# A change to a kernel

A Trainium2 kernel in Tile. Each change is traced through the code before it is run; then its result is given, and at the end why.

## The inputs

From the reference program:

~~~python
D_MODEL = 2048
BATCH = 1
SEQ = 256
DEPTH = 1
DEC_BATCH = 8
DEC_SEQ = 1
PAST_LEN = 2048
PAGE_SIZE = 128
D_MIX = D_MODEL
D_A = D_MIX // 2
D_B = D_MIX - D_A
H_A = 4
DK = D_A // H_A
DV = D_A // H_A
G_B = 8
CONV_W = 3
D_FF = 5504
CHUNK = 64
GATE_CAP = 15.0
EPS = 1e-6
D_IN_TOT = 4 * D_A + 2 * H_A + 3 * D_B
kernel_name = "hymba_mlstm_shortconv_macaron_step"
_drawn_inputs = setup_inputs
def setup_inputs(seed: int = 0) -> dict:
    key = jax.random.key(seed)
    ks = iter(jax.random.split(key, 32))
    f32 = jnp.float32
    def nrm(shape, scale):
        return jax.random.normal(next(ks), shape, f32) * scale
    def gain(shape):
        return 1.0 + nrm(shape, 0.05)
    b_in = jax.random.normal(next(ks), (DEPTH, H_A), f32) * 0.1
    b_fg = 3.0 + jax.random.normal(next(ks), (DEPTH, H_A), f32) * 0.1
    return {
        "x_prompt": nrm((BATCH, SEQ, D_MODEL), 1.0),
        "x_sample": nrm((DEC_BATCH, DEC_SEQ, D_MODEL), 1.0),
        "state_mlstm_C": nrm((DEPTH, DEC_BATCH, H_A, DK, DV), 0.1),
        "state_mlstm_n": nrm((DEPTH, DEC_BATCH, H_A, DK), 0.1),
        "state_mlstm_m": nrm((DEPTH, DEC_BATCH, H_A), 1.0),
        "state_conv": nrm((DEPTH, DEC_BATCH, CONV_W - 1, D_B), 1.0),
        "norm_ffn1": gain((DEPTH, D_MODEL)),
        "ffn1_gate": nrm((DEPTH, D_MODEL, D_FF), D_MODEL ** -0.5),
        "ffn1_up": nrm((DEPTH, D_MODEL, D_FF), D_MODEL ** -0.5),
        "ffn1_down": nrm((DEPTH, D_FF, D_MODEL), D_FF ** -0.5),
        "norm_mix": gain((DEPTH, D_MODEL)),
        "w_in": nrm((DEPTH, D_MODEL, D_IN_TOT), D_MODEL ** -0.5),
        "b_gates": jnp.concatenate([b_in, b_fg], axis=-1),
        "conv_w": nrm((DEPTH, CONV_W, D_B), CONV_W ** -0.5),
        "conv_b": nrm((DEPTH, D_B), 0.02),
        "norm_mlstm": gain((DEPTH, D_A)),
        "norm_conv": gain((DEPTH, D_B)),
        "w_out": nrm((DEPTH, D_MIX, D_MODEL), D_MIX ** -0.5),
        "norm_ffn2": gain((DEPTH, D_MODEL)),
        "ffn2_gate": nrm((DEPTH, D_MODEL, D_FF), D_MODEL ** -0.5),
        "ffn2_up": nrm((DEPTH, D_MODEL, D_FF), D_MODEL ** -0.5),
        "ffn2_down": nrm((DEPTH, D_FF, D_MODEL), D_FF ** -0.5),
        "norm_final": gain((D_MODEL,)),
    }
def setup_inputs(seed=0):
    import zlib
    import numpy as np
    out = dict(_drawn_inputs(seed))
    spreads = {}
    factors = {'conv_b': 4.82, 'norm_mlstm': 3.775, 'norm_ffn2': 3.65}
    for name, (base, spread) in spreads.items():
        noise = np.random.default_rng([zlib.crc32(name.encode()), seed]).standard_normal(out[name].shape)
        drawn = base * np.exp(spread * noise) if base else spread * noise
        out[name] = __import__('jax').numpy.asarray(drawn.astype(out[name].dtype))
    for name, factor in factors.items():
        out[name] = (out[name] * factor).astype(out[name].dtype)
    return out
~~~

## The kernel

This version passes the check below. Parts that the changes do not touch are left out, as marked.

~~~python
from contextlib import ExitStack
import concourse.bass as bass
import concourse.tile as tile
from concourse import mybir
from concourse.masks import make_identity
from concourse._compat import with_exitstack
F32 = mybir.dt.float32
F32R = mybir.dt.float32r
AF = mybir.ActivationFunctionType
ALU = mybir.AluOpType
D = 2048
KB = D // 128
SEQ = 256
NS = 8
T = SEQ + NS
DFF = 5504
NFB = DFF // 128
HALVES = (range(0, 22), range(22, NFB))
DA = 1024
NH = 4
HD = 256
EPS = 1e-6
CAP = 15.0
RS = {n: (2.0 * n) ** (-1.0 / 3.0) for n in (D, HD, 128)}
WK = 8
AHEAD = 3
WARM = 8
FIRST = [(0, 1), (1, 1)] + [(k, 2) for k in range(2, KB, 2)]
V_N1, V_MIX, V_N2, V_FIN = 0, 16, 32, 48
V_ML, V_NC, V_CB, V_CW = 64, 72, 80, 88
NV = 112
Q, K, V, O, GB, GC, XC = (8 * i for i in range(7))
def head_blocks(hd):
    return [p + 2 * hd + i for p in (Q, K, V) for i in range(2)]
def conv_blocks(cb):
    return [GC + cb, XC + cb, GB + cb]
MIX_ORDER = "h0 c0 c1 h1 c2 c3 h2 c4 c5 h3 c6 c7 o0 o1 o2 o3 o4 o5 o6 o7".split()
def mix_blocks(item):
    n = int(item[1])
    return {"h": head_blocks, "c": conv_blocks, "o": lambda ob: [O + ob]}[item[0]](n)
def weight_plan(a):
    plan = []
    def add(key, src, n, m=128):
        parts = -(-n // WK)
        cut = [n * i // parts for i in range(parts + 1)]
        for k0, k1 in zip(cut, cut[1:]):
            plan.append((key, src[:, k0:k1, :], k1 - k0, m, False))
    def ffn(layer, first):
        gu, d = a[f"w{layer}gu"], a[f"w{layer}d"]
        for half, blocks in enumerate(HALVES):
            for j in blocks:
                if j >= first:
                    add((layer, "g", j), gu[j, 0], KB)
                    add((layer, "u", j), gu[j, 1], KB)
            for db in range(KB):
                b0, b1 = blocks[0], blocks[-1] + 1
                add((layer, "d", half, db), d[db][:, b0:b1, :], b1 - b0)
    four = a["w1gu"][0:2].rearrange("j g p k m -> p (j g) k m")
    for k0, n in FIRST:
        plan.append(("four", four[:, :, k0 : k0 + n, :], 4 * n, 128, True))
    ffn("1", 2)
    add("gates", a["wg"], KB, 64)
    for item in MIX_ORDER:
        for b in mix_blocks(item):
            add(("in", b), a["win"][b], KB)
    for db in range(KB):
        add(("out", db), a["wout"][db], KB)
    ffn("2", 0)
    return plan
@with_exitstack
def hymba_step(ctx: ExitStack, tc: tile.TileContext, a: dict):
    nc = tc.nc
    PSUM = bass.MemoryType.PSUM
    const = ctx.enter_context(tc.tile_pool(name="const", bufs=1))
    hpool = ctx.enter_context(tc.tile_pool(name="hpool", bufs=1))
    xpool = ctx.enter_context(tc.tile_pool(name="xpool", bufs=1))
    wpool = ctx.enter_context(tc.tile_pool(name="wpool", bufs=3))
    tmp = ctx.enter_context(tc.tile_pool(name="tmp", bufs=2))
    psum = ctx.enter_context(tc.tile_pool(name="psum", bufs=4, space=PSUM))
    vecs = const.tile([128, NV], F32, name="vecs")
    h = []
    hpair = []
    for kb in range(0, KB, 2):
        t = hpool.tile([128, 2, T], F32, name=f"h{kb}", tag=f"h{kb}")
        hpair.append(t)
        h += [t[:, 0, :], t[:, 1, :]]
    bg = const.tile([64, 1], F32, name="bg")
    nc.gpsimd.dma_start(bg, a["bg"])
    ctx.enter_context(tc.manual_schedule())
    nc.scalar.dma_start(h[0], a["xt"][:, 0, :])
    nc.scalar.dma_start(vecs, a["vecs"])
    ones = const.tile([128, 128], F32, name="ones")
    nc.vector.memset(ones, 1.0)
    warm = const.tile([128, 1], F32, name="warm")
    nc.vector.memset(warm, 0.0)
    nc.scalar.copy(warm, warm)
    for _ in range(WARM):
        idle = psum.tile([128, 512], F32, tag="ps", name="idle", bufs=8)
        nc.tensor.matmul(idle[:, :128], ones, ones, start=True, stop=True)
    zeros = const.tile([128, SEQ], F32, name="zeros")
    nc.vector.memset(zeros, 0.0)
    eps = {}
    for n, s in RS.items():
        eps[n] = const.tile([128, 1], F32, name=f"eps{n}")
        nc.vector.memset(eps[n], EPS / (s * s))
    ident = const.tile([128, 128], F32, name="ident")
    make_identity(nc, ident)
    plan = weight_plan(a)
    ready = []
    def fetch():
        if not plan:
            return
        key, src, n, m, four = plan.pop(0)
        raw = wpool.tile([128, WK, 128], F32, tag="wraw", name="wraw", bufs=4)[:, :n, :m]
        dst = raw.rearrange("p (f k) m -> p f k m", f=4) if four else raw
        nc.sync.dma_start(dst, src)
        hi = wpool.tile([128, WK, 128], F32R, tag="whi", name="whi", bufs=AHEAD + 1)
        nc.scalar.copy(hi[:, :n, :m], raw)
        lo = wpool.tile([128, WK, 128], F32R, tag="wlo", name="wlo", bufs=AHEAD + 1)
        nc.vector.tensor_tensor(
            lo[:, :n, :m], raw, hi[:, :n, :m].bitcast(F32), op=ALU.subtract
        )
        ready.append((key, hi, lo, n))
    seq, agenda = [0], {}
    def at(delta, fn, *args):
        agenda.setdefault(int(seq[0]) + delta, []).append((fn, args))
    def tick(step=None):
        if step is None:
            seq[0] = int(seq[0]) + 1
        else:
            seq[0] += step
        for fn, args in agenda.pop(seq[0], []):
            fn(*args)
    def bank():
        return psum.tile([128, 512], F32, tag="ps", name="ps", bufs=8)
    def three(ps, wh, wl, xk, first, last):
        nc.tensor.matmul(ps, wh, xk[:, 0, :], start=first, stop=False)
        nc.tensor.matmul(ps, wh, xk[:, 1, :], start=False, stop=False)
        nc.tensor.matmul(ps, wl, xk[:, 0, :], start=False, stop=last)
    def product(key, x, order, m=128):
        tick()
        ps = bank()[:m, :T]
        k, half = 0, 0.5
        while k < len(order):
            while plan and len(ready) < AHEAD:
                fetch()
            got, hi, lo, n = ready.pop(0)
            assert got == key, (got, key)
            for i in range(n):
                three(
                    ps, hi[:, i, :m], lo[:, i, :m], x[order[k]], k == 0, k == len(order) - 1
                )
                k += 1
            fetch()
            tick(half)
            half = 0
        return ps
    def products4(x, ahead):
        ps = [bank()[:, :T] for _ in range(4)]
        ahead(FIRST[0])
        fetch()
        for g, (k0, n) in enumerate(FIRST):
            if g + 1 < len(FIRST):
                ahead(FIRST[g + 1])
                fetch()
            else:
                while len(ready) < AHEAD + 1:
                    fetch()
            _, hi, lo, _ = ready.pop(0)
            for k in range(n):
                for j in range(4):
                    three(
                        ps[j], hi[:, n * j + k, :], lo[:, n * j + k, :], x[k0 + k],
                        k0 + k == 0, k0 + k == KB - 1,
                    )
        return ps
    def t264(tag, bufs=2, p=128):
        return tmp.tile([p, T], F32, tag=tag, name=tag, bufs=bufs)
    def split(dst, src, gain=None):
        if gain is None:
            nc.scalar.copy(dst[:, 0, :], src)
            nc.vector.tensor_tensor(
                dst[:, 1, :], src, dst[:, 0, :].bitcast(F32), op=ALU.subtract
            )
        else:
            nc.scalar.activation(dst[:, 0, :], src, AF.Copy, scale=gain)
            nc.vector.scalar_tensor_tensor(
                dst[:, 1, :], src, gain, dst[:, 0, :].bitcast(F32),
                op0=ALU.mult, op1=ALU.subtract,
            )
    def rsqrt(out, ssum, n, later=False):
        s = RS[n]
        y = t264("rs_y", 1)
        w = ssum.shape[-1]
        nc.scalar.activation(
            y[:, :w], ssum, AF.Abs_reciprocal_sqrt, bias=eps[n], scale=1.0 / (n * s * s)
        )
        def newton():
            q = t264("rs_q", 1)
            nc.vector.scalar_tensor_tensor(
                q[:, :w], y[:, :w], -1.0, y[:, :w], op0=ALU.mult, op1=ALU.mult
            )
            nc.vector.scalar_tensor_tensor(
                q[:, :w], ssum, n * EPS, q[:, :w], op0=ALU.add, op1=ALU.mult
            )
            nc.vector.scalar_tensor_tensor(
                out, q[:, :w], 3.0 * n * s * s, y[:, :w], op0=ALU.add, op1=ALU.mult
            )
        if later:
            return newton
        newton()
    def column_sums(*src):
        ps = bank()[:, : src[0].shape[-1]]
        for i, s in enumerate(src):
            nc.tensor.matmul(ps, ones, s, start=(i == 0), stop=(i == len(src) - 1))
        return ps
    class Norm:
        def __init__(self, tag, col):
            self.tag, self.col, self.x, self.acc = tag, col, [None] * KB, None
        def block(self, kb, by_act=False):
            self.cut(kb)
            self.square(kb, by_act)
        def cut(self, kb):
            x = xpool.tile([128, 2, T], F32R, tag=f"x{kb}", name=f"x{self.tag}{kb}")
            split(x, h[kb], vecs[:, self.col + kb : self.col + kb + 1])
            self.x[kb] = x
            return x
        def square(self, kb, by_act=False):
            new = self.acc is None
            sq = t264("acc", 1) if new else t264("sq")
            if by_act:
                nc.scalar.activation(sq, h[kb], AF.Square)
            else:
                nc.gpsimd.tensor_tensor(sq, h[kb], h[kb], op=ALU.mult)
            if new:
                self.acc = sq
            else:
                nc.gpsimd.tensor_tensor(self.acc, self.acc, sq, op=ALU.add)
        def finish(self, *rest):
            self.r = t264("rstd", 1)
            rsqrt(self.r, column_sums(self.acc, *rest), D)
    def ffn(layer, norm, done, start=None):
        with tc.tile_pool(name=f"act_{norm.tag}", bufs=1) as apool:
            first = True
            for half, blocks in enumerate(HALVES):
                act = {}
                for i, j in enumerate(blocks):
                    if start is not None and j < 2:
                        if j == 0:
                            ps4 = start()
                        pg, pu = ps4[2 * j : 2 * j + 2]
                    else:
                        pg = product((layer, "g", j), norm.x, range(KB))
                        pu = None
                    if first:
                        norm.finish()
                        first = False
                    zg = t264("ta")
                    nc.vector.tensor_tensor(zg, pg, norm.r, op=ALU.mult)
                    sg = t264("tb")
                    nc.scalar.activation(sg, zg, AF.Silu)
                    if pu is None:
                        pu = product((layer, "u", j), norm.x, range(KB))
                    zu = t264("tc")
                    nc.vector.tensor_tensor(zu, pu, norm.r, op=ALU.mult)
                    nc.vector.tensor_tensor(zu, zu, sg, op=ALU.mult)
                    t = apool.tile([128, 2, T], F32R, tag=f"a{i}", name=f"a{i}")
                    split(t, zu)
                    act[j] = t
                for db in range(KB):
                    ps = product((layer, "d", half, db), act, list(blocks))
                    nc.vector.scalar_tensor_tensor(
                        h[db], ps, 0.5, h[db], op0=ALU.mult, op1=ALU.add
                    )
                    if half == 1:
                        done(db)
    n1 = Norm("1", V_N1)
    def ahead(part):
        k0, n = part
        if k0:
            nc.sync.dma_start(
                hpair[k0 // 2][:, k0 % 2 : k0 % 2 + n, :], a["xt"][:, k0 : k0 + n, :]
            )
        for kb in range(k0, k0 + n):
            n1.block(kb, kb % 2 == 0)
    nm = Norm("m", V_MIX)
    ffn("1", n1, nm.block, lambda: products4(n1.x, ahead))
    n2 = Norm("2", V_N2)
    mix(tc, a, nm, n2, h, dict(
        const=const, tmp=tmp, psum=psum, ident=ident, ones=ones, zeros=zeros, vecs=vecs, bg=bg,
        product=product, split=split, rsqrt=rsqrt, column_sums=column_sums, t264=t264,
        bank=bank, at=at, tick=tick,
    ))
    nf = Norm("f", V_FIN)
    def done(kb):
        gain = vecs[:, V_FIN + kb : V_FIN + kb + 1]
        if kb < KB - 1:
            nf.square(kb)
            nc.scalar.activation(h[kb], h[kb], AF.Copy, scale=gain)
        else:
            sq = t264("sq")
            nc.vector.tensor_tensor(sq, h[kb], h[kb], op=ALU.mult)
            nf.finish(sq)
            nc.scalar.activation(h[kb], h[kb], AF.Copy, scale=gain)
    ffn("2", n2, done)
    for kb in range(KB):
        nc.vector.tensor_tensor(h[kb], h[kb], nf.r, op=ALU.mult)
        if kb < 2:
            nc.sync.dma_start(a["yt"][:, kb, :], h[kb])
        elif kb % 2:
            nc.sync.dma_start(a["yt"][:, kb - 1 : kb + 1, :], hpair[kb // 2])
def mix(tc, a, nm, n2, h, e):
    nc = tc.nc
    const, tmp, psum, vecs, zeros, ones = (
        e["const"], e["tmp"], e["psum"], e["vecs"], e["zeros"], e["ones"])
    ident, bg = e["ident"], e["bg"]
    product, split, rsqrt, column_sums, t264 = (
        e["product"], e["split"], e["rsqrt"], e["column_sums"], e["t264"])
    bank, at, tick = e["bank"], e["at"], e["tick"]
    all_k = range(KB)
    def project(b, out=None, tag="ta"):
        ps = product(("in", b), nm.x, all_k)
        z = out if out is not None else t264(tag)
        nc.vector.tensor_tensor(z, ps, nm.r, op=ALU.mult)
        return z
    outer = ExitStack()
    keep = outer.enter_context(tc.tile_pool(name="keep", bufs=1))
    x3 = [None] * 16
    for cb in range(8):
        x3[8 + cb] = keep.tile([128, 2, T], F32R, tag=f"yb{cb}", name=f"yb{cb}")
    ha = [keep.tile([128, 2, T], F32, tag=f"ha{i}", name=f"ha{i}") for i in range(NH)]
    inner = ExitStack()
    mp = inner.enter_context(tc.tile_pool(name="mixp", bufs=1))
    psg = product("gates", nm.x, all_k, m=64)
    nm.finish()
    zg = t264("ta", p=64)
    nc.vector.tensor_tensor(zg, psg, nm.r[:64], op=ALU.mult)
    bg15 = const.tile([64, 1], F32, name="bg15")
    nc.vector.tensor_scalar_mul(bg15, bg, 1.0 / CAP)
    gl = mp.tile([64, T], F32, name="gl")
    la, lb, lc = (t264(tag, p=64) for tag in ("tb", "tc", "yc"))
    f = slice(32, 64)
    rows = mp.tile([8, 2 * HD + 2], F32, tag="r", name="rows")
    rows = rows[:4, : 2 * SEQ].rearrange("p (j t) -> p j t", j=2)
    drows = tc.dram_tile([4, 2, SEQ], F32, name="drows")
    icol = mp.tile([128, 2, 4], F32, name="icol")
    sm = mp.tile([8, 6, 4], F32, name="sm")
    mi, ms, si, wi, em, rd = (sm[:, i, :] for i in range(6))
    m0 = mp.tile([8, 4], F32, name="m0")
    nc.gpsimd.dma_start(m0, a["m0"])
    buf = mp.tile([128, 8, NS, 2], F32, name="buf")
    nc.gpsimd.dma_start(buf, a["conv0"])
    cvp = mp.tile([128, 8, 2], F32, name="cvp")
    cvs = mp.tile([128, 8, NS, 2], F32, name="cvs")
    def gates_cap():
        nc.scalar.activation(zg, zg, AF.Tanh, bias=bg15, scale=1.0 / CAP)
        nc.vector.tensor_scalar_mul(gl, zg, CAP)
        nc.scalar.activation(la[f], gl[f], AF.Abs)
        nc.scalar.activation(la[f], la[f], AF.Exp, scale=-1.0)
    def gates_log():
        nc.vector.tensor_scalar_add(lb[f], la[f], 2.0)
        nc.vector.reciprocal(lb[f], lb[f])
        nc.vector.tensor_tensor(la[f], la[f], lb[f], op=ALU.mult)
        nc.vector.tensor_tensor(lb[f], la[f], la[f], op=ALU.mult)
        nc.vector.tensor_scalar_mul(lc[f], lb[f], 1.0 / 15.0)
    def gates_series():
        for n in (13, 11, 9, 7, 5, 3):
            nc.vector.scalar_tensor_tensor(
                lc[f], lc[f], 1.0 / n, lb[f], op0=ALU.add, op1=ALU.mult
            )
    def gates_rows():
        nc.vector.scalar_tensor_tensor(lc[f], lc[f], 1.0, la[f], op0=ALU.add, op1=ALU.mult)
        nc.vector.tensor_scalar_min(lb[f], gl[f], 0.0)
        nc.vector.scalar_tensor_tensor(gl[f], lc[f], -2.0, lb[f], op0=ALU.mult, op1=ALU.add)
        nc.vector.tensor_copy(rows[:, 0, :], gl[32:36, :SEQ])
        nc.vector.tensor_tensor_scan(
            rows[:, 1, :], rows[:, 0, :], gl[0:4, :SEQ], 0.0, op0=ALU.add, op1=ALU.max
        )
        nc.gpsimd.dma_start(drows, rows)
        nc.gpsimd.dma_start(a["m_p"], rows[:, 1, SEQ - 1 : SEQ])
    def gates_by_token():
        pst = bank()
# ... lines 383 to 390 left out
        gs = mp.tile([8, 64], F32, name="gs")
# ... lines 392 to 397 left out
        nc.scalar.activation(em, ms, AF.Exp, scale=-1.0)
# ... lines 399 to 401 left out
    class Head:
        def __init__(self, hd):
            self.hd = hd
            self.n = mp.tile([8, HD], F32, tag="n", name="n")
# ... lines 406 to 412 left out
            for n, b in enumerate(head_blocks(hd)):
                t = mp.tile([128, T], F32, tag=f"qkv{n}", name="qkv", bufs=2)
# ... lines 415 to 437 left out
        def load_decays(self):
            self.bc = mp.tile([128, 2, SEQ], F32, tag="bc", name="bc", bufs=1)
            nc.gpsimd.dma_start(self.bc, drows[self.hd].partition_broadcast(128))
        def mask_log_f(self):
            self.ex = []
            for sb in range(2):
                w = SEQ - 128 * sb
                x = mp.tile([128, w], F32, tag=f"ex{sb}", name="ex", bufs=2)
                nc.gpsimd.affine_select(
                    x, self.bc[:, 0, 128 * sb :], pattern=[[1, w]], compare_op=ALU.is_gt,
                    fill=0.0, base=0, channel_multiplier=-1,
                )
                self.ex.append(x)
        def decays(self):
            for sb, x in enumerate(self.ex):
                w = SEQ - 128 * sb
                nc.vector.tensor_tensor_scan(
                    x, x, zeros[:, :w], icol[:, sb, self.hd : self.hd + 1],
                    op0=ALU.add, op1=ALU.add,
                )
                nc.vector.tensor_tensor(x, x, self.bc[:, 1, 128 * sb :], op=ALU.subtract)
        def decays_exp(self):
            for x in self.ex:
                nc.scalar.activation(x, x, AF.Exp)
            self.emb = mp.tile([128, SEQ], F32, tag="emb", name="emb", bufs=2)
            nc.scalar.activation(self.emb, self.bc[:, 1, :], AF.Exp, scale=-1.0)
        def mask_decays(self):
            for sb, x in enumerate(self.ex):
                nc.gpsimd.affine_select(
                    x, x, pattern=[[1, SEQ - 128 * sb]], compare_op=ALU.is_ge,
                    fill=0.0, base=0, channel_multiplier=-1,
                )
        def scores(self):
            self.ps = ps = bank()
            for sb in range(2):
                w = SEQ - 128 * sb
                for i in range(2):
                    nc.tensor.matmul(
                        ps[:, 256 * sb : 256 * sb + w],
                        self.k[i][:, 128 * sb : 128 * sb + 128], self.q[i][:, 128 * sb : SEQ],
                        start=(i == 0), stop=(i == 1),
                    )
        def weigh(self):
            self.p = []
            for sb in range(2):
                w = SEQ - 128 * sb
                t = mp.tile([128, w], F32, tag=f"p{sb}", name="p")
                nc.vector.scalar_tensor_tensor(
                    t, self.ps[:, 256 * sb : 256 * sb + w], 1.0 / 16.0, self.ex[sb],
                    op0=ALU.mult, op1=ALU.mult,
                )
                self.p.append(t)
        def by_token(self):
            self.pk, self.pv = pk, pv = bank(), bank()
            for sb in range(2):
                for i in range(2):
                    c = slice(256 * sb + 128 * i, 256 * sb + 128 * i + 128)
                    s = slice(128 * sb, 128 * sb + 128)
                    nc.tensor.transpose(pk[:, c], self.k[i][:, s], ident)
                    nc.tensor.transpose(pv[:, c], self.v[i][:, s], ident)
        def keys_values(self):
            pk, pv = self.pk, self.pv
            self.vt = vt = mp.tile([128, 2, HD + 1], F32, tag="vt", name="vt")
            nc.gpsimd.memset(vt[:, :, HD : HD + 1], 1.0)
            self.kt = kt = mp.tile([128, 2, HD], F32, tag="kt", name="kt")
            for sb in range(2):
                w = SEQ - 128 * sb
                nc.vector.tensor_scalar(
                    kt[:, sb, :], pk[:, 256 * sb : 256 * sb + 256],
                    self.ex[sb][:, w - 1 : w], 1.0 / 16.0, op0=ALU.mult, op1=ALU.mult,
                )
            nc.scalar.copy(vt[:, :, :HD], pv.rearrange("p (s c) -> p s c", s=2))
# ... lines 510 to 522 left out
        def size(self):
            self.den = mp.tile([128, SEQ], F32, tag="den", name="den")
            nc.scalar.activation(self.den, self.pd[:, :SEQ], AF.Abs)
        def invert(self):
            nc.vector.tensor_tensor(self.den, self.den, self.emb, op=ALU.max)
            nc.vector.reciprocal(self.den, self.den)
        def divide(self):
            for eb in range(2):
                nc.vector.tensor_tensor(
                    ha[self.hd][:, eb, :SEQ], self.pn[:, 256 * eb : 256 * eb + 256], self.den,
                    op=ALU.mult,
                )
        def state(self):
            self.pc = []
            for db in range(2):
                pc = bank()
                self.pc.append(pc)
                for sb in range(2):
                    nc.tensor.matmul(
                        pc[:, : HD + 1], self.kt[:, sb, 128 * db : 128 * db + 128],
                        self.vt[:, sb, :], start=(sb == 0), stop=(sb == 1),
                    )
        def keep_state(self):
            co = mp.tile([128, 2, HD + 1], F32, tag="co", name="co")
            for db, pc in enumerate(self.pc):
                nc.scalar.copy(co[:, db, :], pc[:, : HD + 1])
            nc.gpsimd.dma_start(a["c_p"][:, self.hd], co)
        def samples(self):
            self.pq = pq = bank()
            for i in range(2):
                nc.tensor.transpose(
                    pq[:8, 128 * i : 128 * i + 128], self.q[i][:, SEQ:T], ident
                )
                nc.tensor.transpose(
                    pq[:8, 256 + 128 * i : 384 + 128 * i], self.k[i][:, SEQ:T], ident
                )
        def sample_vectors(self):
            hd, pq = self.hd, self.pq
            self.vs = vs = mp.tile([128, 2, NS], F32, tag="vs", name="vs", bufs=2)
            for i in range(2):
                nc.gpsimd.tensor_copy(vs[:, i, :], self.v[i][:, SEQ:T])
            r = mp.tile([8, 2 * HD + 2], F32, tag="r", name="r")
# ... lines 565 to 573 left out
            junk = mp.tile([128, HD], F32, tag="jk", name="jk")[:8]
# ... lines 575 to 586 left out
        def sample_state(self, n):
            c = mp.tile([128, 2, 2, HD], F32, tag="cs", name="cs", bufs=3)
            nc.gpsimd.dma_start(
                c, a["c0"][2 * n : 2 * n + 2, self.hd].rearrange("b p e d -> p b e d")
            )
            self.c.append(c)
        def sample_rows(self, n):
            rb = mp.tile([128, 2, 2 * HD + 2], F32, tag="rb", name="rb", bufs=3)
            nc.gpsimd.dma_start(rb, self.dr[2 * n : 2 * n + 2].partition_broadcast(128))
            self.rb.append(rb)
        def sample_update(self, n):
            rb, c = self.rb[n], self.c[n]
            for b in range(2):
                wk = rb[:, b, HD : 2 * HD]
                vk = mp.tile([128, HD], F32, tag="vk", name="vk", bufs=2)
# ... lines 602 to 608 left out
                for eb, add in enumerate((vk, wk)):
                    nc.gpsimd.tensor_tensor(c[:, b, eb], c[:, b, eb], add, op=ALU.add)
        def sample_output(self, n):
            rb, c = self.rb[n], self.c[n]
            nc.gpsimd.dma_start(
                a["c_s"][2 * n : 2 * n + 2, self.hd].rearrange("b p e d -> p b e d"), c
            )
            num = mp.tile([128, 2, 2], F32, tag="num", name="num", bufs=2)
            jk = mp.tile([128, HD], F32, tag="jk", name="jk", bufs=1)
# ... lines 618 to 623 left out
            for eb in range(2):
                nc.vector.tensor_tensor(
                    ha[self.hd][:, eb, SEQ + 2 * n : SEQ + 2 * n + 2], num[:, eb, :],
                    rb[:, :, 2 * HD + 1], op=ALU.mult,
                )
        def squares(self):
            x = ha[self.hd]
            self.sq, sq1 = t264("rs"), t264("rs_q", 1)
            for i, t in enumerate((self.sq, sq1)):
                nc.gpsimd.tensor_tensor(t, x[:, i, :], x[:, i, :], op=ALU.mult)
            nc.gpsimd.tensor_tensor(self.sq, self.sq, sq1, op=ALU.add)
        def norm(self):
            self.rs = t264("rs")
            self.newton = rsqrt(self.rs, column_sums(self.sq), HD, later=True)
        def scale(self):
            self.newton()
            x, rs = ha[self.hd], self.rs
            for i in range(2):
                nc.vector.tensor_tensor(x[:, i, :], x[:, i, :], rs, op=ALU.mult)
    class Conv:
        def __init__(self, cb):
            self.cb = cb
            self.zc = project(GC + cb, tag="ta")
            self.zx = project(XC + cb, tag="tb")
            at(1, self.inputs)
            at(1.5, self.first_tap)
            at(2, self.other_taps)
            at(3, self.gated)
            at(3.5, self.square)
            at(4, self.sums)
            at(4.5, self.scale)
            at(5, self.high)
            at(5.5, self.low)
            self.zb = project(GB + cb, tag="tc")
        def inputs(self):
            cb, zc, zx = self.cb, self.zc, self.zx
            self.u = u = mp.tile([128, SEQ + 2 + 3 * NS], F32, tag="u", name="u", bufs=2)
            us = u[:, SEQ + 2 :].rearrange("p (b j) -> p b j", j=3)
            nc.gpsimd.memset(u[:, 0:2], 0.0)
            nc.vector.tensor_tensor(u[:, 2 : SEQ + 2], zc[:, :SEQ], zx[:, :SEQ], op=ALU.mult)
            nc.gpsimd.tensor_copy(us[:, :, 0:2], buf[:, cb])
            nc.vector.tensor_tensor(us[:, :, 2], zc[:, SEQ:], zx[:, SEQ:], op=ALU.mult)
            nc.gpsimd.tensor_copy(cvp[:, cb, :], u[:, SEQ : SEQ + 2])
            nc.gpsimd.tensor_copy(cvs[:, cb], us[:, :, 1:3])
            self.y = y = t264("yc")
            self.taps = (
                (y[:, :SEQ], lambda j: u[:, j : j + SEQ]),
                (y[:, SEQ:], lambda j: us[:, :, j]),
            )
        def col(self, j):
            return vecs[:, V_CW + 8 * j + self.cb : V_CW + 8 * j + self.cb + 1]
        def first_tap(self):
            bias = vecs[:, V_CB + self.cb : V_CB + self.cb + 1]
            for dst, tap in self.taps:
                nc.scalar.activation(dst, tap(0), AF.Identity, bias=bias, scale=self.col(0))
        def other_taps(self):
            for dst, tap in self.taps:
                for j in (1, 2):
                    nc.vector.scalar_tensor_tensor(
                        dst, tap(j), self.col(j), dst, op0=ALU.mult, op1=ALU.add
                    )
        def gated(self):
            y = self.y
            nc.vector.tensor_tensor(y, y, self.zb, op=ALU.mult)
        def square(self):
            self.sq = t264("sq")
            nc.scalar.activation(self.sq, self.y, AF.Square)
        def sums(self):
            self.rs = t264("rs")
            self.newton = rsqrt(self.rs, column_sums(self.sq), 128, later=True)
        def scale(self):
            self.newton()
            col = vecs[:, V_NC + self.cb : V_NC + self.cb + 1]
            nc.vector.scalar_tensor_tensor(
                self.y, self.y, col, self.rs, op0=ALU.mult, op1=ALU.mult
            )
        def high(self):
            nc.scalar.copy(x3[8 + self.cb][:, 0, :], self.y)
        def low(self):
            t = x3[8 + self.cb]
            nc.vector.tensor_tensor(
                t[:, 1, :], self.y, t[:, 0, :].bitcast(F32), op=ALU.subtract
            )
    def gate(ob):
        zo = project(O + ob, tag="ta")
        so = t264("tb")
        nc.scalar.activation(so, zo, AF.Sigmoid)
        t = ha[ob // 2][:, ob % 2, :]
        nc.vector.scalar_tensor_tensor(
            t, t, vecs[:, V_ML + ob : V_ML + ob + 1], so, op0=ALU.mult, op1=ALU.mult
        )
    last = len(MIX_ORDER) - 2
    for item in MIX_ORDER[:last]:
        {"h": Head, "c": Conv, "o": gate}[item[0]](int(item[1]))
    nc.gpsimd.dma_start(a["conv_p"], cvp)
    nc.gpsimd.dma_start(a["conv_s"], cvs)
    inner.close()
    with tc.tile_pool(name="x3a", bufs=1, reuse_waits="tile") as x3p:
        def cut(ob):
            x3[ob] = x3p.tile([128, 2, T], F32R, tag=f"xa{ob}", name=f"xa{ob}")
            split(x3[ob], ha[ob // 2][:, ob % 2, :])
        tail = [int(item[1]) for item in MIX_ORDER[last:]]
        for ob in range(8):
            if ob not in tail:
                at(1 + 0.5 * (ob // 2), cut, ob)
        for ob in tail:
            gate(ob)
            cut(ob)
        order = list(range(8, 16)) + list(range(8))
        for db in range(KB):
            ps = product(("out", db), x3, order)
            nc.vector.tensor_tensor(h[db], h[db], ps, op=ALU.add)
            n2.block(db)
    outer.close()
def _f(x):
    import numpy as np
    return np.ascontiguousarray(x)
def _blocks(w, cols=128):
    k, n = w.shape
    return _f(w.reshape(k // 128, 128, n // cols, cols).transpose(2, 1, 0, 3))
def _cols(v):
    return v.reshape(-1, 128).T
def kernel(**inputs):
    import numpy as np
    import concourse.bacc as bacc
    from concourse.bass_utils import run_bass_kernel_spmd
    i = {k: np.asarray(v) for k, v in inputs.items()}
    arrays = {}
    x = np.concatenate([i["x_prompt"].reshape(SEQ, D), i["x_sample"].reshape(NS, D)], 0)
    arrays["xt"] = _f(x.T.reshape(KB, 128, T).transpose(1, 0, 2))
    for n in "12":
        g, u = _blocks(i[f"ffn{n}_gate"][0]), _blocks(i[f"ffn{n}_up"][0])
# ... lines 756 to 762 left out
    arrays["win"] = _blocks(np.concatenate([w[:, :g0], w[:, c0:]], 1))
    order = list(range(8, 16)) + list(range(8))
    wo = i["w_out"][0].reshape(KB, 128, D)[order].reshape(D, D)
    arrays["wout"] = _blocks(wo)
    bg = np.zeros((64, 1), w.dtype)
    bg[0:4, 0], bg[32:36, 0] = i["b_gates"][0, :4], i["b_gates"][0, 4:]
    arrays["bg"] = bg
    arrays["vecs"] = _f(np.concatenate(
        [_cols(i["norm_ffn1"][0]), _cols(i["norm_mix"][0]), _cols(i["norm_ffn2"][0]),
         _cols(i["norm_final"]), _cols(i["norm_mlstm"][0]), _cols(i["norm_conv"][0]),
# ... lines 773 to 778 left out
    outs = {
        "yt": (128, KB, T), "c_p": (128, NH, 2, HD + 1), "m_p": (NH, 1), "conv_p": (128, 8, 2),
        "c_s": (NS, NH, 128, 2, HD), "n_s": (NS, NH, HD), "m_s": (NS, NH),
        "conv_s": (128, 8, NS, 2),
# ... lines 783 to 785 left out
    for name, arr in arrays.items():
        feed[f"in_{name}"] = arr
        aps[name] = nc.dram_tensor(f"in_{name}", arr.shape, F32, kind="ExternalInput").ap()
    for name, shape in outs.items():
        aps[name] = nc.dram_tensor(f"out_{name}", shape, F32, kind="ExternalOutput").ap()
# ... lines 791 to 810 left out
~~~

## The check

Each version is built for the chip and then run in the instruction-level simulator with its race detector on. The run must end, and the outputs must be finite and agree with the reference within bounds. A version can fail by a data race, a semaphore race, a deadlock, NaN or inf, wrong values, a read of memory that it has not written, or a refusal by the build. The simulator fills memory that was never written with NaN and refuses most reads of bytes that still belong to an earlier tile. Tile gives a tile its slot at its first write; tiles of one tag take their slots in the order in which the code first writes them, while other ready work may be reordered; a deadlock over slots is found when the kernel is built. The race detector takes semaphore waits and drains, with what follows from them, as order. Queue order serves between TensorE's matmuls and transposes, except in the row-tile case below; on another engine it does not order a compute instruction's write after an earlier compute instruction's read, whatever the distance. It also counts as data races, when nothing orders them, two engines on one PSUM bank and 32-partition quadrant, reads included; two matmuls from different row tiles of one tiling mode into one bank and quadrant; and two Pool instructions in which different Q7 cores both read or both write the same 16 partitions, the cores being counted from each operand's start partition. A wait on an engine's compute instruction covers its earlier compute instructions. Most reads of SBUF or PSUM bytes last written under another tensor's name are refused, padding included.

## Change 1, to the kernel above

~~~diff
--- before.py
+++ after.py
@@ -6,6 +6,7 @@
 from concourse._compat import with_exitstack
 F32 = mybir.dt.float32
 F32R = mybir.dt.float32r
+F16 = mybir.dt.float16
 AF = mybir.ActivationFunctionType
 ALU = mybir.AluOpType
 D = 2048
@@ -21,10 +22,14 @@
 HD = 256
 EPS = 1e-6
 CAP = 15.0
-RS = {n: (2.0 * n) ** (-1.0 / 3.0) for n in (D, HD, 128)}
 WK = 8
-AHEAD = 3
 WARM = 8
+SW, SX, S3 = 2.0**14, 2.0**8, 2.0**8
+SA = {"1": 2.0**9, "2": 2.0**7}
+SEEN = 16
+SUMS = (2.0**20, 2.0**60)
+SQUARES = (2.0, 2.0**29)
+NSTAT = 320
 FIRST = [(0, 1), (1, 1)] + [(k, 2) for k in range(2, KB, 2)]
 V_N1, V_MIX, V_N2, V_FIN = 0, 16, 32, 48
 V_ML, V_NC, V_CB, V_CW = 64, 72, 80, 88
@@ -67,10 +72,22 @@
         add(("out", db), a["wout"][db], KB)
     ffn("2", 0)
     return plan
+def hymba_step(tc: tile.TileContext, a: dict):
+    with tc.tile_pool(name="verdict", bufs=1) as pool:
+        bad = pool.tile([1, 1], mybir.dt.int32, name="bad")
+        step(tc, a, bad)
+        again = tc.nc.values_load(bad, min_val=0, max_val=1)
+    with tc.If(again > 0):
+        step(tc, a)
 @with_exitstack
-def hymba_step(ctx: ExitStack, tc: tile.TileContext, a: dict):
+def step(ctx: ExitStack, tc: tile.TileContext, a: dict, bad=None):
     nc = tc.nc
     PSUM = bass.MemoryType.PSUM
+    half_size = bad is not None
+    PART = F16 if half_size else F32R
+    sw, sx, s3 = (SW, SX, S3) if half_size else (1.0, 1.0, 1.0)
+    sa = SA if half_size else {"1": 1.0, "2": 1.0}
+    AHEAD = 5 if half_size else 3
     const = ctx.enter_context(tc.tile_pool(name="const", bufs=1))
     hpool = ctx.enter_context(tc.tile_pool(name="hpool", bufs=1))
     xpool = ctx.enter_context(tc.tile_pool(name="xpool", bufs=1))
@@ -99,27 +116,43 @@
         nc.tensor.matmul(idle[:, :128], ones, ones, start=True, stop=True)
     zeros = const.tile([128, SEQ], F32, name="zeros")
     nc.vector.memset(zeros, 0.0)
-    eps = {}
-    for n, s in RS.items():
-        eps[n] = const.tile([128, 1], F32, name=f"eps{n}")
-        nc.vector.memset(eps[n], EPS / (s * s))
+    rs, eps = {}, {}
+    for n, g in ((D, 1.0 / (sw * sx)), (D, 1.0), (HD, 1.0), (128, 1.0)):
+        rs[n, g] = s = (g / (2.0 * n)) ** (1.0 / 3.0)
+        eps[n, g] = const.tile([128, 1], F32, name=f"eps{n}_{g}")
+        nc.vector.memset(eps[n, g], EPS / (s * s))
+    gains = vecs
+    if half_size:
+        gains = const.tile([128, V_FIN], F32, name="gains")
+        nc.vector.tensor_scalar_mul(gains, vecs[:, :V_FIN], sx)
     ident = const.tile([128, 128], F32, name="ident")
     make_identity(nc, ident)
     plan = weight_plan(a)
     ready = []
+    def high(dst, src, scale=1.0):
+        if half_size or not isinstance(scale, float):
+            nc.scalar.activation(dst, src, AF.Copy, scale=scale)
+        else:
+            nc.scalar.copy(dst, src)
+    def low(dst, src, hi, scale=1.0):
+        hi = hi if half_size else hi.bitcast(F32)
+        if half_size or not isinstance(scale, float):
+            nc.vector.scalar_tensor_tensor(
+                dst, src, scale, hi, op0=ALU.mult, op1=ALU.subtract
+            )
+        else:
+            nc.vector.tensor_tensor(dst, src, hi, op=ALU.subtract)
     def fetch():
         if not plan:
             return
         key, src, n, m, four = plan.pop(0)
-        raw = wpool.tile([128, WK, 128], F32, tag="wraw", name="wraw", bufs=4)[:, :n, :m]
+        raw = wpool.tile([128, WK, 128], F32, tag="wraw", name="wraw", bufs=AHEAD + 1)[:, :n, :m]
         dst = raw.rearrange("p (f k) m -> p f k m", f=4) if four else raw
         nc.sync.dma_start(dst, src)
-        hi = wpool.tile([128, WK, 128], F32R, tag="whi", name="whi", bufs=AHEAD + 1)
-        nc.scalar.copy(hi[:, :n, :m], raw)
-        lo = wpool.tile([128, WK, 128], F32R, tag="wlo", name="wlo", bufs=AHEAD + 1)
-        nc.vector.tensor_tensor(
-            lo[:, :n, :m], raw, hi[:, :n, :m].bitcast(F32), op=ALU.subtract
-        )
+        hi = wpool.tile([128, WK, 128], PART, tag="whi", name="whi", bufs=AHEAD + 1)
+        high(hi[:, :n, :m], raw, sw)
+        lo = wpool.tile([128, WK, 128], PART, tag="wlo", name="wlo", bufs=AHEAD + 1)
+        low(lo[:, :n, :m], raw, hi[:, :n, :m], sw)
         ready.append((key, hi, lo, n))
     seq, agenda = [0], {}
     def at(delta, fn, *args):
@@ -151,7 +184,8 @@
                     ps, hi[:, i, :m], lo[:, i, :m], x[order[k]], k == 0, k == len(order) - 1
                 )
                 k += 1
-            fetch()
+            if k < len(order):
+                fetch()
             tick(half)
             half = 0
         return ps
@@ -176,24 +210,48 @@
         return ps
     def t264(tag, bufs=2, p=128):
         return tmp.tile([p, T], F32, tag=tag, name=tag, bufs=bufs)
-    def split(dst, src, gain=None):
-        if gain is None:
-            nc.scalar.copy(dst[:, 0, :], src)
-            nc.vector.tensor_tensor(
-                dst[:, 1, :], src, dst[:, 0, :].bitcast(F32), op=ALU.subtract
-            )
-        else:
-            nc.scalar.activation(dst[:, 0, :], src, AF.Copy, scale=gain)
-            nc.vector.scalar_tensor_tensor(
-                dst[:, 1, :], src, gain, dst[:, 0, :].bitcast(F32),
-                op0=ALU.mult, op1=ALU.subtract,
-            )
-    def rsqrt(out, ssum, n, later=False):
-        s = RS[n]
+    def split(dst, src, scale):
+        high(dst[:, 0, :], src, scale)
+        low(dst[:, 1, :], src, dst[:, 0, :], scale)
+    stat = squares = None
+    stats, norms, verdicts = [], [], []
+    if half_size:
+        stat = const.tile([128, NSTAT], F32, name="stat")
+        nc.gpsimd.memset(stat, 2.0 * SUMS[0])
+        squares = const.tile([128, 8], F32, name="squares")
+    def watch(ps, rows=None):
+        if half_size:
+            j = len(stats)
+            stats.append(j)
+            for r in rows or [slice(0, 128)]:
+                nc.vector.tensor_reduce(
+                    stat[r, j : j + 1], ps[r, T - SEEN : T], axis=mybir.AxisListType.X,
+                    op=ALU.add, apply_absolute_value=True,
+                )
+    def watch_norm(ssum):
+        if half_size:
+            j = 2 * len(norms)
+            norms.append(j)
+            for i, op in enumerate((ALU.min, ALU.add)):
+                nc.vector.tensor_reduce(
+                    squares[:, j + i : j + i + 1], ssum, axis=mybir.AxisListType.X, op=op
+                )
+    def judge(x, bounds):
+        n = x.shape[-1]
+        ok = tmp.tile([128, NSTAT], F32, tag="ok", name="ok", bufs=1)[:, :n]
+        nc.vector.tensor_scalar(ok, x, bounds[0], None, op0=ALU.is_ge)
+        nc.vector.scalar_tensor_tensor(
+            ok, x, bounds[1], ok, op0=ALU.is_le, op1=ALU.mult
+        )
+        all_ok = const.tile([128, 1], F32, name=f"verdict{len(verdicts)}")
+        nc.vector.tensor_reduce(all_ok, ok, axis=mybir.AxisListType.X, op=ALU.min)
+        verdicts.append(all_ok)
+    def rsqrt(out, ssum, n, g=1.0, later=False):
+        s = rs[n, g]
         y = t264("rs_y", 1)
         w = ssum.shape[-1]
         nc.scalar.activation(
-            y[:, :w], ssum, AF.Abs_reciprocal_sqrt, bias=eps[n], scale=1.0 / (n * s * s)
+            y[:, :w], ssum, AF.Abs_reciprocal_sqrt, bias=eps[n, g], scale=1.0 / (n * s * s)
         )
         def newton():
             q = t264("rs_q", 1)
@@ -221,8 +279,8 @@
             self.cut(kb)
             self.square(kb, by_act)
         def cut(self, kb):
-            x = xpool.tile([128, 2, T], F32R, tag=f"x{kb}", name=f"x{self.tag}{kb}")
-            split(x, h[kb], vecs[:, self.col + kb : self.col + kb + 1])
+            x = xpool.tile([128, 2, T], PART, tag=f"x{kb}", name=f"x{self.tag}{kb}")
+            split(x, h[kb], gains[:, self.col + kb : self.col + kb + 1])
             self.x[kb] = x
             return x
         def square(self, kb, by_act=False):
@@ -236,9 +294,12 @@
                 self.acc = sq
             else:
                 nc.gpsimd.tensor_tensor(self.acc, self.acc, sq, op=ALU.add)
-        def finish(self, *rest):
+        def finish(self, *rest, last=False):
             self.r = t264("rstd", 1)
-            rsqrt(self.r, column_sums(self.acc, *rest), D)
+            self.ssum = column_sums(self.acc, *rest)
+            rsqrt(self.r, self.ssum, D, 1.0 if last else 1.0 / (sw * sx))
+            if not last:
+                at(2, watch_norm, self.ssum)
     def ffn(layer, norm, done, start=None):
         with tc.tile_pool(name=f"act_{norm.tag}", bufs=1) as apool:
             first = True
@@ -257,6 +318,7 @@
                         first = False
                     zg = t264("ta")
                     nc.vector.tensor_tensor(zg, pg, norm.r, op=ALU.mult)
+                    watch(pg)
                     sg = t264("tb")
                     nc.scalar.activation(sg, zg, AF.Silu)
                     if pu is None:
@@ -264,16 +326,18 @@
                     zu = t264("tc")
                     nc.vector.tensor_tensor(zu, pu, norm.r, op=ALU.mult)
                     nc.vector.tensor_tensor(zu, zu, sg, op=ALU.mult)
-                    t = apool.tile([128, 2, T], F32R, tag=f"a{i}", name=f"a{i}")
-                    split(t, zu)
+                    t = apool.tile([128, 2, T], PART, tag=f"a{i}", name=f"a{i}")
+                    split(t, zu, sa[layer])
+                    watch(pu)
                     act[j] = t
                 for db in range(KB):
                     ps = product((layer, "d", half, db), act, list(blocks))
                     nc.vector.scalar_tensor_tensor(
-                        h[db], ps, 0.5, h[db], op0=ALU.mult, op1=ALU.add
+                        h[db], ps, 0.5 / (sw * sa[layer]), h[db], op0=ALU.mult, op1=ALU.add
                     )
                     if half == 1:
                         done(db)
+                    watch(ps)
     n1 = Norm("1", V_N1)
     def ahead(part):
         k0, n = part
@@ -289,7 +353,8 @@
     mix(tc, a, nm, n2, h, dict(
         const=const, tmp=tmp, psum=psum, ident=ident, ones=ones, zeros=zeros, vecs=vecs, bg=bg,
         product=product, split=split, rsqrt=rsqrt, column_sums=column_sums, t264=t264,
-        bank=bank, at=at, tick=tick,
+        bank=bank, at=at, tick=tick, watch=watch, high=high, low=low, PART=PART, s3=s3,
+        out_scale=1.0 / (sw * s3),
     ))
     nf = Norm("f", V_FIN)
     def done(kb):
@@ -300,8 +365,14 @@
         else:
             sq = t264("sq")
             nc.vector.tensor_tensor(sq, h[kb], h[kb], op=ALU.mult)
-            nf.finish(sq)
+            nf.finish(sq, last=True)
             nc.scalar.activation(h[kb], h[kb], AF.Copy, scale=gain)
+    early = []
+    def judge_early():
+        early.append(len(stats))
+        judge(stat[:, : early[0]], SUMS)
+    if half_size:
+        at(2 * NFB + 2 * KB - 8, judge_early)
     ffn("2", n2, done)
     for kb in range(KB):
         nc.vector.tensor_tensor(h[kb], h[kb], nf.r, op=ALU.mult)
@@ -309,6 +380,18 @@
             nc.sync.dma_start(a["yt"][:, kb, :], h[kb])
         elif kb % 2:
             nc.sync.dma_start(a["yt"][:, kb - 1 : kb + 1, :], hpair[kb // 2])
+    if half_size:
+        watch_norm(nf.ssum)
+        judge(stat[:, early[0] : len(stats)], SUMS)
+        judge(squares, SQUARES)
+        ps = bank()[:1, :1]
+        for i, v in enumerate(verdicts):
+            nc.tensor.matmul(
+                ps, v, ones[:, :1], start=(i == 0), stop=(i == len(verdicts) - 1)
+            )
+        some = const.tile([1, 1], F32, name="some")
+        nc.vector.tensor_scalar(some, ps, 128.0 * len(verdicts) - 0.5, None, op0=ALU.is_lt)
+        nc.vector.tensor_copy(bad, some)
 def mix(tc, a, nm, n2, h, e):
     nc = tc.nc
     const, tmp, psum, vecs, zeros, ones = (
@@ -317,17 +400,19 @@
     product, split, rsqrt, column_sums, t264 = (
         e["product"], e["split"], e["rsqrt"], e["column_sums"], e["t264"])
     bank, at, tick = e["bank"], e["at"], e["tick"]
+    watch, high, low, PART = e["watch"], e["high"], e["low"], e["PART"]
     all_k = range(KB)
     def project(b, out=None, tag="ta"):
         ps = product(("in", b), nm.x, all_k)
         z = out if out is not None else t264(tag)
         nc.vector.tensor_tensor(z, ps, nm.r, op=ALU.mult)
+        watch(ps)
         return z
     outer = ExitStack()
     keep = outer.enter_context(tc.tile_pool(name="keep", bufs=1))
     x3 = [None] * 16
     for cb in range(8):
-        x3[8 + cb] = keep.tile([128, 2, T], F32R, tag=f"yb{cb}", name=f"yb{cb}")
+        x3[8 + cb] = keep.tile([128, 2, T], PART, tag=f"yb{cb}", name=f"yb{cb}")
     ha = [keep.tile([128, 2, T], F32, tag=f"ha{i}", name=f"ha{i}") for i in range(NH)]
     inner = ExitStack()
     mp = inner.enter_context(tc.tile_pool(name="mixp", bufs=1))
@@ -335,6 +420,7 @@
     nm.finish()
     zg = t264("ta", p=64)
     nc.vector.tensor_tensor(zg, psg, nm.r[:64], op=ALU.mult)
+    watch(psg, [slice(0, 4), slice(32, 36)])
     bg15 = const.tile([64, 1], F32, name="bg15")
     nc.vector.tensor_scalar_mul(bg15, bg, 1.0 / CAP)
     gl = mp.tile([64, T], F32, name="gl")
@@ -650,10 +736,10 @@
             at(2, self.other_taps)
             at(3, self.gated)
             at(3.5, self.square)
-            at(4, self.sums)
-            at(4.5, self.scale)
-            at(5, self.high)
-            at(5.5, self.low)
+            at(4.5, self.sums)
+            at(5, self.scale)
+            at(5.5, self.high)
+            at(6, self.low)
             self.zb = project(GB + cb, tag="tc")
         def inputs(self):
             cb, zc, zx = self.cb, self.zc, self.zx
@@ -698,12 +784,10 @@
                 self.y, self.y, col, self.rs, op0=ALU.mult, op1=ALU.mult
             )
         def high(self):
-            nc.scalar.copy(x3[8 + self.cb][:, 0, :], self.y)
+            high(x3[8 + self.cb][:, 0, :], self.y, e["s3"])
         def low(self):
             t = x3[8 + self.cb]
-            nc.vector.tensor_tensor(
-                t[:, 1, :], self.y, t[:, 0, :].bitcast(F32), op=ALU.subtract
-            )
+            low(t[:, 1, :], self.y, t[:, 0, :], e["s3"])
     def gate(ob):
         zo = project(O + ob, tag="ta")
         so = t264("tb")
@@ -720,8 +804,8 @@
     inner.close()
     with tc.tile_pool(name="x3a", bufs=1, reuse_waits="tile") as x3p:
         def cut(ob):
-            x3[ob] = x3p.tile([128, 2, T], F32R, tag=f"xa{ob}", name=f"xa{ob}")
-            split(x3[ob], ha[ob // 2][:, ob % 2, :])
+            x3[ob] = x3p.tile([128, 2, T], PART, tag=f"xa{ob}", name=f"xa{ob}")
+            split(x3[ob], ha[ob // 2][:, ob % 2, :], e["s3"])
         tail = [int(item[1]) for item in MIX_ORDER[last:]]
         for ob in range(8):
             if ob not in tail:
@@ -732,8 +816,11 @@
         order = list(range(8, 16)) + list(range(8))
         for db in range(KB):
             ps = product(("out", db), x3, order)
-            nc.vector.tensor_tensor(h[db], h[db], ps, op=ALU.add)
+            nc.vector.scalar_tensor_tensor(
+                h[db], ps, e["out_scale"], h[db], op0=ALU.mult, op1=ALU.add
+            )
             n2.block(db)
+            watch(ps)
     outer.close()
 def _f(x):
     import numpy as np
~~~

### Trace

**Step 1. Hunks in order.**
- Constants: adds `F16`, the scales `SW=2^14`, `SX=S3=2^8`, `SA`, bounds and `NSTAT=320`; drops `RS` and the global `AHEAD`.
- `hymba_step`: pool `verdict`, int32 `bad`, a first `step`, `values_load`, a second `step` under `tc.If`.
- `step` head: `PART`, scales, `AHEAD` 5 or 3.
- `rs`/`eps` keyed by `(n, g)`; new tile `gains` [128, 48].
- `high`, `low`, `fetch`: tags `wraw`, `whi`, `wlo` get `AHEAD+1` slots, parts in `PART`.
- `product`: no `fetch` after the last chunk.
- `split`, `stat`, `squares`, `watch`, `watch_norm`, `judge` (tag `ok`), `rsqrt` with `g`.
- `Norm`: `gains`, `ssum` kept, `at(2, watch_norm)`.
- `ffn`: `watch` on `pg`, `pu`, `ps`; down scale.
- Tail: `judge_early`, a verdict matmul in a `ps` bank, `some`, `bad`.
- `mix`: `watch`, `PART` for `yb`/`xa`, Conv steps moved by half a tick, `out_scale`.

**Step 2. Do the scales cancel?** With `s^3 = g/(2n)` and r the wanted inverse root, `y = s·r`, `q = -(ssum+n·EPS)·y² = -n·s²`, and `out = (q+3n·s²)·y = 2n·s³·r = g·r`. Gate, up and `in` products carry `sw·sx = 2^22`, and `finish` passes `g = 1/(sw*sx)`. Down products carry `sw·sa[layer]`, removed by `0.5 / (sw * sa[layer])`. Out products carry `sw·s3`, removed by `out_scale`. `nf.finish(sq, last=True)` uses g = 1, and `done` scales with `vecs`, not `gains`. Head and Conv use keys `(HD,1.0)` and `(128,1.0)`, both built. Every factor is undone once.

**Step 3. Can an fp16 part exceed 65504?**
- Weights: std 0.022, peak near 0.13, times 16384 is about 2100.
- `x` for layers 1 and mix: peak near 6·1.15·256, about 1800.
- `x` for layer 2: the mixer adds rms about 1.7, so `h` has rms about 2 and peak about 10; 10·4.2·256 is about 11000.
- `xa`: a norm over 256 values bounds an element by 16; 16·4.5·256 is about 18400. `yb`: 11.3·1.2·256 is about 3500.
- Activations: over 1.45 million products of two unit normals the peak is about 14. Layer 1 gives 14·512 = 7200. Layer 2 gives 14·3.65²·128, about 24000; overflow needs a product of 38.

No part reaches inf. The low parts are about 2^-11 of the high ones: a weight near 360 leaves about 0.1, far above the fp16 normal minimum 6e-5. The pair holds about 22 bits, and `three` drops only lo·lo, of relative size 2^-22.

**Step 4. Operands.** Matmuls take fp16 on both sides and write fp32 PSUM. `high` writes fp16 to SBUF from ScalarE. `low` has two SBUF inputs that both start at partition 0; for the gates chunk both are [128, 8, 64]. `watch` and `watch_norm` are VectorE reads with a single PSUM input, within the one-input limit of the Trainium skill's "PSUM — Partial Sum Buffer". In the first `step`, GpSimd gains only the `stat` memset in SBUF. The verdict matmul is `v` [128,1] against `ones[:, :1]` into [1,1], three terms with `start` on the first. On `apply_absolute_value` the Trainium skill does not say.

**Step 5. Weight slots.** In `products4`, `ready` holds 2 entries for g = 0 to 7; at g = 8 it fills to 6, the current one included, against 6 slots of `whi` and `wlo`. After the pop it holds 5. First `product`: pop leaves 4, `fetch` 5, pop 4, no fetch; the next `while` refills to 5. Down products have three chunks (7, 7, 8 or 7, 7, 7) and follow the same pattern. At the end `plan` is empty and `ready` drains. Each fetch is traced after the matmuls that free a slot, so no cycle forms. With `AHEAD=3` the counts are 4 against 4 slots.

**Step 6. Space.** First pass weights: 6·4 + 6·2 + 6·2 = 48 KiB, equal to the former 16·3. The `x`, `a`, `yb` and `xa` tiles halve; `stat` and `ok` add 1280 bytes each. The second `step` starts after the first one's pools and `verdict` close, and has the old sizes. It builds `eps2048_1.0` twice under one tag; the first copy has no reader, so its slot is free for the second memset.

**Step 7. Is every judged byte written?** `watch` calls: 86 + 32 = 118 per FFN, 1 for gates, 24 + 24 + 8 = 56 projections, 16 out products; 309 in all, below 320. `memset(stat, 2.0 * SUMS[0])` covers the rows the gates column skips. `squares` has no memset, so all 8 columns need a writer. `n1.finish` runs at seq 0 and books key 2; products j = 2 gate and up tick to 1 and 2, so it fires. `nm` and `n2` book two ticks ahead with many products to follow. `nf` is called directly. That is four norms, columns 0 to 7, each from a 128-partition `ssum`. `judge_early` is booked 110 ticks ahead and FFN 2 has 118 products; it fires with 191 + 109 = 300 columns, leaving 9 for the second `judge`. `gains` is written from `vecs` before the first `cut`.

**Step 8. PSUM banks.** `ssum` now lives two ticks longer. For `n1`: four banks of `products4`, `ssum`, then the gate product of j = 2; the read is traced at tick 2 before the next `bank()`. That is at most 6 of 8. ScalarE reads `ssum` in `rsqrt`; `newton` on VectorE needs `y` and so waits on that read, and `watch_norm` comes later on the same engine. `pg`, `pu` and `ps` are read by VectorE only, and the bank's release depends on the added reads.

**Step 9. Conv timing.** With XC at tick s: `sums` s+4.5, `scale` s+5, `high` s+5.5, `low` s+6. For c7, GB is s+1 and o0 to o5 are s+2 to s+7, so all fire before `inner.close()` and before the out products. Tag `yc`: c1 writes at s+4.5 while c0 lives to s+6, two slots; c2 writes at s+13.5. `rs_y` is written at 4.5 and read at 5. `column_sums` now falls inside a product's group but opens its own bank. The Head agenda in `__init__`, which shares `rs`, `rs_y` and `rs_q`, is left out.

**Step 10. The branch.** Sums of 16 magnitudes are near 2^26 for gate and up, 2^26 for down in layer 1, 2^28 in layer 2, all inside [2^20, 2^60]. Each `ssum` minimum is in the thousands; the largest total is about 2048·264·25 = 1.4e7, below 2^29. The verdict sum is 384, not below 383.5, so `bad` = 0 and the `If` body is skipped. `values_load` reads `bad` after `tensor_copy(bad, some)` while `verdict` is open.

**Step 11. Weighing.** No printed line gives a certain fault. Possible ones, by order met: a build refusal over the second `step` under `tc.If`, then a slot cycle with the unseen Head agenda, then ordering around `values_load`. The riskiest new access is `judge(squares, SQUARES)` on a tile without a memset, closed by `at(2, watch_norm, self.ssum)` firing three times plus `watch_norm(nf.ssum)`. The version is expected to pass.

Verdict before the run: it passes the check (chance of passing: 66 in 100).

### Result

The version passed the check. It also gave the right result on a Trainium2 chip.

## Why change 1 passed

A near version produced NaN or inf:

~~~text
NonfiniteError: the PE array's copy of I-1029's weights has 16384 nonfinite elements, 100%
~~~

From that version to this one:

~~~diff
--- before.py
+++ after.py
@@ -185,5 +185,6 @@
                 )
                 k += 1
-            fetch()
+            if k < len(order):
+                fetch()
             tick(half)
             half = 0
@@ -236,5 +237,5 @@
                     squares[:, j + i : j + i + 1], ssum, axis=mybir.AxisListType.X, op=op
                 )
-    def judge(x, bounds, turn=None):
+    def judge(x, bounds):
         n = x.shape[-1]
         ok = tmp.tile([128, NSTAT], F32, tag="ok", name="ok", bufs=1)[:, :n]
@@ -243,25 +244,7 @@
             ok, x, bounds[1], ok, op0=ALU.is_le, op1=ALU.mult
         )
-        if turn is not None:
-            nc.vector.tensor_scalar(
-                ok[:, turn], ok[:, turn], -1.0, 1.0, op0=ALU.mult, op1=ALU.add
-            )
         all_ok = const.tile([128, 1], F32, name=f"verdict{len(verdicts)}")
         nc.vector.tensor_reduce(all_ok, ok, axis=mybir.AxisListType.X, op=ALU.min)
         verdicts.append(all_ok)
-    def try_overflow():
-        w = const.tile([128, 2, 128], F16, name="w_over")
-        x = const.tile([128, 2, SEEN], F16, name="x_over")
-        one = ones[:, :SEEN]
-        for which in range(2):
-            for t, src, scale in ((w, ones, 1e9 if which == 0 else 1.0),
-                                  (x, one, 1e9 if which == 1 else 1.0)):
-                split(t, src, scale)
-            ps = bank()[:, T - SEEN : T]
-            three(ps, w[:, 0, :], w[:, 1, :], x, True, True)
-            nc.vector.tensor_reduce(
-                stat[:, which : which + 1], ps, axis=mybir.AxisListType.X, op=ALU.add,
-                apply_absolute_value=True,
-            )
     def rsqrt(out, ssum, n, g=1.0, later=False):
         s = rs[n, g]
@@ -357,7 +340,4 @@
                     watch(ps)
     n1 = Norm("1", V_N1)
-    if half_size:
-        stats += [0, 1]
-        at(8, try_overflow)
     def ahead(part):
         k0, n = part
@@ -391,5 +371,5 @@
     def judge_early():
         early.append(len(stats))
-        judge(stat[:, : early[0]], SUMS, slice(0, 2))
+        judge(stat[:, : early[0]], SUMS)
     if half_size:
         at(2 * NFB + 2 * KB - 8, judge_early)
~~~

The change could most easily have broken on fp16 range. Each operand of `three` is scaled and its high part written as `PART` by `high`; past the fp16 maximum 65504 the high part is inf, and `low` then subtracts inf. The rule comes from the message: the simulator stops when a matmul's weights are nonfinite.

`SW, SX, S3 = 2.0**14, 2.0**8, 2.0**8` and `SA = {"1": 2.0**9, "2": 2.0**7}` keep the parts in range. The tightest case is layer 2, where gains carry the factor 3.65: 3.65²·128 ≈ 1705, so overflow needs a product of unit normals above 38.

The near version overflowed on purpose. `at(8, try_overflow)` ran `split(t, src, scale)` with scale `1e9` on `ones` into the F16 tile `w_over`. On `which == 0`, `three` loads `w[:, 0, :]`, 128·128 = 16384 elements, all inf: the count and the 100% in the message. I-1029 is likely that first matmul; the message names no tile. The stub was meant to produce inf for `judge` to invert through `turn`; how a chip treats it is not run. The passing version deletes the stub, and `split` and `three` see only real data under the fixed scales. The same diff also puts `fetch()` under `if k < len(order)`; that changes when a weight chunk is fetched, not its values, and `ready` stays within the six slots either way. The fp32r fallback under `tc.If(again > 0)` is not shown to have run.

The trace in hindsight. Step 3 decided it, checking every fp16 part against 65504. Step 3 is false in "the pair holds about 22 bits" for all parts: weights below 0.125/16384 give subnormal low parts, harmless here. Step 8's "at most 6 of 8" holds: the bank calls up to the read are the four of `products4`, `ssum` and the gate product of j = 2, and `pu` takes its bank after the tick. Step 10's sums are estimates, and step 9 rested on the left-out Head agenda. The pass settles the build doubts over `tc.If`, `values_load` and `apply_absolute_value`, and the slot cycle; it does not show whether the fallback body ran.

To carry over. When split matmul operands move to fp16 with fixed scales, bound each scaled high part against 65504 using the input gains, and check that no self-test feeds inf into matmul weights, since the simulator stops on them.
